# A change to a kernel

A Trainium2 kernel in Tile. Each change is traced through the code before it is run; then its result is given, and at the end why.

## The inputs

From the reference program:

~~~python
D_MODEL = 2048
BATCH = 1
SEQ = 512
DEPTH = 2
DEC_BATCH = 1
DEC_SEQ = 64
PAST_LEN = 128
CHUNK = 64
N_MIXERS = 2
N_A_LAYERS = (DEPTH + 1) // 2
N_B_LAYERS = DEPTH // 2
EPS = 1e-6
NEG_INF = -1e30
A_HEADS = 16
A_HEAD_DIM = D_MODEL // A_HEADS
A_WIDTH = A_HEADS * A_HEAD_DIM
A_LEFT_CHUNKS = 8
A_WINDOW = A_LEFT_CHUNKS * CHUNK
A_BAND = A_WINDOW + CHUNK
REL_CLIP = 128
A_SCALE = A_HEAD_DIM ** -0.5
B_HEADS = 16
B_NOPE = 128
B_ROPE = 64
B_V = 128
B_QK = B_NOPE + B_ROPE
B_Q_RANK = D_MODEL // 4
B_KV_RANK = 512
B_WIDTH = B_HEADS * B_V
B_IN = B_Q_RANK + B_KV_RANK + B_ROPE + B_WIDTH
B_SCALE = B_QK ** -0.5
ROPE_THETA = 10000.0
Q_BLOCK = 128
kernel_name = 'hybrid_chunkband_mla_streaming_step'
_drawn_inputs = setup_inputs
def setup_inputs(seed: int = 0) -> dict:
    key = jax.random.key(seed)
    ks = jax.random.split(key, 26)
    f32 = jnp.float32
    def nrm(k, shape, scale):
        return jax.random.normal(k, shape, f32) * scale
    def gain(k, shape):
        return 1.0 + 0.01 * jax.random.normal(k, shape, f32)
    a_cache = min(A_WINDOW, PAST_LEN)
    na, nb = N_A_LAYERS, N_B_LAYERS
    return {
        'x_prompt': nrm(ks[0], (BATCH, SEQ, D_MODEL), 1.0),
        'x_sample': nrm(ks[1], (DEC_BATCH, DEC_SEQ, D_MODEL), 1.0),
        'cache_a_k': nrm(ks[2], (na, DEC_BATCH, a_cache, A_HEADS, A_HEAD_DIM), 1.0),
        'cache_a_v': nrm(ks[3], (na, DEC_BATCH, a_cache, A_HEADS, A_HEAD_DIM), 1.0),
        'cache_b_ckv': nrm(ks[4], (nb, DEC_BATCH, PAST_LEN, B_KV_RANK), 1.0),
        'cache_b_krope': nrm(ks[5], (nb, DEC_BATCH, PAST_LEN, B_ROPE), 1.0),
        'a_ln': gain(ks[6], (na, D_MODEL)),
        'w_a_in': nrm(ks[7], (na, D_MODEL, 4 * A_WIDTH), D_MODEL ** -0.5),
        'a_q_norm': gain(ks[8], (na, A_HEAD_DIM)),
        'a_k_norm': gain(ks[9], (na, A_HEAD_DIM)),
        'a_rel_bias': nrm(ks[10], (na, A_HEADS, 2 * REL_CLIP + 1), 0.2),
        'w_a_out': nrm(ks[11], (na, A_WIDTH, D_MODEL), A_WIDTH ** -0.5),
        'b_ln': gain(ks[12], (nb, D_MODEL)),
        'w_b_in': nrm(ks[13], (nb, D_MODEL, B_IN), D_MODEL ** -0.5),
        'b_q_a_norm': gain(ks[14], (nb, B_Q_RANK)),
        'w_b_uq': nrm(ks[15], (nb, B_Q_RANK, B_HEADS * B_QK), B_Q_RANK ** -0.5),
        'b_kv_a_norm': gain(ks[16], (nb, B_KV_RANK)),
        'w_b_uk': nrm(ks[17], (nb, B_KV_RANK, B_HEADS * B_NOPE), B_KV_RANK ** -0.5),
        'w_b_uv': nrm(ks[18], (nb, B_KV_RANK, B_HEADS * B_V), B_KV_RANK ** -0.5),
        'b_q_nope_norm': gain(ks[19], (nb, B_NOPE)),
        'b_k_nope_norm': gain(ks[20], (nb, B_NOPE)),
        'b_q_rope_norm': gain(ks[21], (nb, B_ROPE)),
        'b_k_rope_norm': gain(ks[22], (nb, B_ROPE)),
        'w_b_out': nrm(ks[23], (nb, B_WIDTH, D_MODEL), B_WIDTH ** -0.5),
    }
def setup_inputs(seed=0):
    import zlib
    import numpy as np
    out = dict(_drawn_inputs(seed))
    spreads = {}
    factors = {'a_ln': 5.536,
     'a_q_norm': 8.0,
     'a_k_norm': 5.043,
     'a_rel_bias': 4.244,
     'b_ln': 5.72,
     'b_q_a_norm': 8.0,
     'b_kv_a_norm': 5.603,
     'b_q_nope_norm': 8.0,
     'b_k_nope_norm': 8.0,
     'b_q_rope_norm': 8.0,
     'b_k_rope_norm': 6.953,
     'cache_a_k': 8.0,
     'cache_a_v': 8.0}
    for name, (base, spread) in spreads.items():
        noise = np.random.default_rng([zlib.crc32(name.encode()), seed]).standard_normal(out[name].shape)
        drawn = base * np.exp(spread * noise) if base else spread * noise
        out[name] = __import__('jax').numpy.asarray(drawn.astype(out[name].dtype))
    for name, factor in factors.items():
        out[name] = (out[name] * factor).astype(out[name].dtype)
    return out
~~~

## The kernel

This version passes the check below.

~~~python
import numpy as np
import concourse.bass as bass
import concourse.tile as tile
from concourse import mybir
F32 = mybir.dt.float32
F32R = mybir.dt.float32r
AF = mybir.ActivationFunctionType
ALU = mybir.AluOpType
P = 128
D = 2048
KT = 16
NS = 64
NP = 512
N = NS + NP
NC = 128
NK = NC + N
PK = NC + NS
H = 16
EPS = 1e-6
BIG = 1e30
HUGE = 3e38
A_SCALE = 128 ** -0.5
B_SCALE = 192 ** -0.5
WH = 512
G_LNA, G_LNB, G_CQ, G_CKV, G_AQ, G_AK, G_QN, G_KN, G_QR, G_KR = 0, 16, 32, 36, 40, 41, 42, 43, 44, 45
N_G = 46
class Order:
    def __init__(self, slots):
        self.now = 0.0
        self.free = {t: [0.0] * n for t, n in slots.items()}
        self.streams = []
        self.count = 0
    def spawn(self, rank, gen):
        self.streams.append([rank, self.count, gen, 0.0])
        self.count += 1
        self.streams.sort(key=lambda s: s[:2])
    def ready_at(self, w):
        if w is None:
            return 0.0
        if isinstance(w, str):
            return min(self.free[w])
        if callable(w):
            return 0.0 if w() else None
        return w
    def run(self):
        while self.streams:
            at = [(self.ready_at(s[3]), s) for s in self.streams]
            at = [(t, s) for t, s in at if t is not None]
            assert at, "streams wait for each other"
            go = next((s for t, s in at if t <= self.now), None)
            if go is None:
                self.now = min(t for t, _ in at)
                continue
            try:
                go[3] = next(go[2])
            except StopIteration:
                self.streams.remove(go)
    def take(self, tag):
        f = self.free[tag]
        f[f.index(min(f))] = float("inf")
    def give(self, tag, after):
        f = self.free[tag]
        f[f.index(float("inf"))] = self.now + after
class Weights:
    def __init__(self, load, parts, ahead):
        self.load, self.parts, self.ahead = load, list(parts), ahead
        self.next, self.got = 0, []
    def prefetch(self, n):
        while len(self.got) < n and self.next < len(self.parts):
            self.got.append(self.load(*self.parts[self.next]))
            self.next += 1
    def get(self):
        self.prefetch(self.ahead + 1)
        return self.got.pop(0)
def build(tc, xT, wa_in, wa_out, wb_in, wuqk, wuqr, wuv, wb_out, kcT, vc, ckvcT, krcT, gains, rtab,
          ident, cosT, sinT, yT, kT, vT, ckvT, krT):
    nc = tc.nc
    nc.scalar.preload_act_table_set("natural_log_exp_and_others")
    with tc.manual_schedule(engines={mybir.EngineType.PE}):
        encoder(tc, xT, wa_in, wa_out, wb_in, wuqk, wuqr, wuv, wb_out, kcT, vc, ckvcT, krcT, gains, rtab,
                ident, cosT, sinT, yT, kT, vT, ckvT, krT)
def encoder(tc, xT, wa_in, wa_out, wb_in, wuqk, wuqr, wuv, wb_out, kcT, vc, ckvcT, krcT, gains, rtab,
            ident, cosT, sinT, yT, kT, vT, ckvT, krT):
    nc = tc.nc
    ACT = nc.scalar
    V = nc.vector
    od_ = Order({"mm": 2, "st": 1, "x": 2})
    def pool(name, bufs=1, side="left", space=None):
        kw = dict(name=name, bufs=bufs)
        if space is None:
            kw["side"] = side
            kw["reuse_waits"] = "tile"
        else:
            kw["space"] = space
        g = tc.tile_pool(**kw)
        return g, g.__enter__()
    def close(g):
        g.__exit__(None, None, None)
    g_d, dram = pool("dram", space=bass.MemoryType.DRAM)
    g_p, psum = pool("psum", space=bass.MemoryType.PSUM)
    g_c, cp = pool("const")
    g_w, wp = pool("weights")
    x1d = dram.tile([D, N], F32, name="x1d")
    od = dram.tile([D, N], F32, name="od")
    qrd = dram.tile([D, N], F32, name="qrd")
    def ps_of(tag, name):
        od_.take(tag)
        if tag == "x":
            return psum.tile([P, 512], F32, tag="x", bufs=2, name=name)
        return psum.tile([P, 2, 512], F32, tag=tag, bufs=2 if tag == "mm" else 1, name=name)
    def two(ap):
        return ap.rearrange("p (c n) -> p c n", c=2)
    def matmul(out, lhs, rhs, start, stop):
        n = rhs.shape[-1]
        if rhs.dtype == F32R:
            od_.now += (n / 2.4 + 3) / 1e3 if n >= 256 else 0.213
        else:
            od_.now += 4 * (max(n, 128) / 2.4 + 2) / 1e3
        nc.tensor.matmul(out, lhs, rhs, start=start, stop=stop)
    def transpose(out, in_):
        od_.now += 0.109
        nc.tensor.transpose(out=out, in_=in_, identity=idt)
    idt = cp.tile([P, P], F32, name="idt")
    gn = cp.tile([P, N_G], F32, name="gn")
    nc.gpsimd.dma_start(gn, gains)
    nc.gpsimd.dma_start(idt, ident)
    ones = cp.tile([P, P], F32R, name="ones")
    V.memset(ones.bitcast(F32), 1.0)
    blk = cp.tile([P, P], F32R, name="blk")
    V.memset(blk.bitcast(F32), 0.0)
    V.memset(blk[0:64, 0:64].bitcast(F32), 1.0)
    V.memset(blk[64:128, 64:128].bitcast(F32), 1.0)
    gs = cp.tile([P, 8], F32, name="gs")
    epst = cp.tile([P, 1], F32, name="epst")
    V.memset(epst, EPS)
    onet = cp.tile([P, 1], F32, name="onet")
    V.memset(onet, 1.0)
    def gain(col, to, factor):
        V.tensor_scalar_mul(gs[:, to:to + 1], gn[:, col:col + 1], factor)
        return gs[:, to:to + 1]
    gaq = gain(G_AQ, 0, A_SCALE / 256)
    gak = gain(G_AK, 1, -1.0 / 256)
    gqn = gain(G_QN, 2, B_SCALE / 256)
    gkn = gain(G_KN, 3, -1.0 / 256)
    gqr = gain(G_QR, 4, B_SCALE / 128)
    gkr = gain(G_KR, 5, -1.0 / 128)
    gkva = cp.tile([P, 4], F32, name="gkva")
    V.tensor_scalar_mul(gkva, gn[:, G_CKV:G_CKV + 4], -1.0 / 1024)
    def split(src, hi, lo):
        ACT.copy(hi, src)
        V.tensor_tensor(out=lo, in0=src, in1=hi.bitcast(F32), op=ALU.subtract)
    def split_g(src, col, hi, lo):
        ACT.activation(hi, src, AF.Identity, scale=col)
        V.scalar_tensor_tensor(out=lo, in0=src, scalar=col, in1=hi.bitcast(F32),
                               op0=ALU.mult, op1=ALU.subtract)
    def wload(src, name):
        raw = wp.tile([P, WH], F32, tag="wraw", bufs=3, name=name + "r")
        hi = wp.tile([P, WH], F32R, tag="whi", bufs=4, name=name + "h")
        lo = wp.tile([P, WH], F32R, tag="wlo", bufs=4, name=name + "l")
        nc.sync.dma_start(raw, src)
        split(raw, hi, lo)
        return hi, lo
    def parts_of(w2d, tiles, name, n=4):
        for m in tiles:
            for part in range(n):
                yield w2d[m * P:(m + 1) * P, part * WH:(part + 1) * WH], f"{name}{m}_{part}"
    def mm3(out, lhs, rhs, first, last):
        for j, (a, b) in enumerate(((0, 0), (0, 1), (1, 0))):
            for c in range(len(out)):
                matmul(out[c], lhs[a], rhs[c][b], start=first and j == 0, stop=last and j == 2)
    def proj(ps, ws, xs, width, nkt=KT, before=None):
        hh = width // 2
        for kt in range(nkt):
            if kt % 4 == 0:
                hi, lo = ws.get()
            if before is not None:
                yield from before(kt)
            s = slice(kt % 4 * P, kt % 4 * P + P)
            mm3([ps[:, c, :hh] for c in range(2)], (hi[:, s], lo[:, s]),
                [[x[:, c * hh:(c + 1) * hh] for x in xs[kt]] for c in range(2)], kt == 0, kt == nkt - 1)
            yield None
    def square_sum(acc, src, tp, w, first, name):
        if first:
            ACT.activation(acc, src, AF.Square)
            return
        sq = tp("sq", F32, name + "sq")[:, :w]
        ACT.activation(sq, src, AF.Square)
        V.tensor_tensor(out=acc, in0=acc, in1=sq, op=ALU.add)
    def col_sums(sq, tp, w, ones_ap, name, wait=2.0):
        sh = tp("sqh", F32R, name + "sh")[:, :w]
        sl = tp("sql", F32R, name + "sl")[:, :w]
        split(sq, sh, sl)
        h = w // 2
        yield od_.now + wait
        yield "st"
        st = ps_of("st", name + "st")
        for j, s in enumerate((sh, sl)):
            for c in range(2):
                matmul(st[:, c, :h], ones_ap, s[:, c * h:(c + 1) * h], start=j == 0, stop=j == 1)
        return st
    def squares(src, tp, w, ones_ap, name):
        sq = tp("sq", F32, name + "sq")[:, :w]
        ACT.activation(sq, src, AF.Square)
        return (yield from col_sums(sq, tp, w, ones_ap, name, L_SQ))
    def rnorm(st, n, tp, w, name, base=None, coef=None, xq=None):
        h = w // 2
        y = tp("y0", F32, name + "y")[:, :w]
        t = tp("t", F32, name + "t")[:, :w]
        plain = base is None and xq is None
        if plain:
            ACT.activation(two(y), st[:, :, :h], AF.Ln, scale=1.0 / n, bias=epst[:, 0:1])
        else:
            if base is None:
                V.tensor_scalar_add(two(xq), st[:, :, :h], n * EPS)
            else:
                xq = tp("sq", F32, name + "xq")[:, :w]
                V.scalar_tensor_tensor(out=two(xq), in0=two(base), scalar=coef, in1=st[:, :, :h],
                                       op0=ALU.mult, op1=ALU.add)
            ACT.activation(y, xq, AF.Ln, scale=1.0 / n)
        ACT.activation(y, y, AF.Exp, scale=-0.5)
        ACT.activation(t, y, AF.Square)
        if plain:
            V.scalar_tensor_tensor(out=two(t), in0=st[:, :, :h], scalar=n * EPS, in1=two(t),
                                   op0=ALU.add, op1=ALU.mult)
        else:
            V.tensor_tensor(out=t, in0=t, in1=xq, op=ALU.mult)
        od_.give("st", 5.0 if plain else 1.5)
        V.scalar_tensor_tensor(out=t, in0=t, scalar=3.0 * n, in1=y, op0=ALU.subtract, op1=ALU.mult)
        return t
    def scaled(raw, col, z):
        V.scalar_tensor_tensor(out=raw, in0=raw, scalar=col, in1=z, op0=ALU.mult, op1=ALU.mult)
    def raw_of(ps, tp, w, name):
        raw = tp("raw", F32, name)[:, :w]
        ACT.copy(two(raw), ps[:, :, :w // 2])
        od_.give("mm", 1.5)
        return raw
    def gate(ps, rs, dst, tp, name):
        V.tensor_tensor(out=two(dst), in0=ps[:, :, :288], in1=two(rs), op=ALU.mult)
        od_.give("mm", 1.5)
        u = tp("t", F32, name + "u")[:, :N]
        ACT.activation(u, dst, AF.Abs)
        ACT.activation(u, u, AF.Exp, scale=-1.0)
        ACT.activation(u, u, AF.Ln, bias=onet[:, 0:1])
        V.scalar_tensor_tensor(out=u, in0=dst, scalar=0.0, in1=u, op0=ALU.min, op1=ALU.subtract)
        ACT.activation(u, u, AF.Exp)
        V.tensor_tensor(out=dst, in0=dst, in1=u, op=ALU.mult)
    def softmax(s_ps, w, nb, pp, name):
        pr = pp.tile([P, 512], F32, tag="P", bufs=2, name=name + "P")[:, :w]
        sm = pp.tile([P, 4], F32, tag="sm", bufs=4, name=name + "sm")
        V.tensor_tensor_reduce(out=pr, in0=s_ps, in1=nb, op0=ALU.add, op1=ALU.min, scale=1.0,
                               scalar=HUGE, accum_out=sm[:, 0:1])
        od_.give("x", L_X)
        ACT.activation(pr, pr, AF.Exp, bias=sm[:, 0:1], scale=-1.0, accum_out=sm[:, 1:2])
        V.reciprocal(sm[:, 2:3], sm[:, 1:2])
        V.tensor_scalar_mul(pr, pr, sm[:, 2:3])
        return pr
    def attention(score, scored, nb, nbs, pt, vhl, vcache, vnew, sg, pp, name):
        pr, done = {}, {}
        def s_tile(i):
            yield "x"
            s = ps_of("x", f"{name}s{i}")
            if i < 0:
                score(s[:, :256], 0, 0, 256)
                pr[i] = softmax(s[:, :PK], PK, nbs, pp, name + "s")
            else:
                w = (i + 1) * P
                score(s[:, :max(w, 256)], NS + i * P, PK, max(w, 256))
                pr[i] = softmax(s[:, :w], w, nb[:, 512 - w:], pp, f"{name}{i}")
            done[i] = od_.now + L_SM
        def t_tile(i):
            yield done[i]
            yield "x"
            tps = ps_of("x", f"{name}t{i}")
            if i < 0:
                transpose(tps[:, :P], pr[i][:, :P])
                transpose(tps[:NS, P:2 * P], pr[i][:, P:PK])
                pts = pp.tile([P, 2 * P], F32, tag="pts", bufs=1, name=name + "pts")
                ACT.copy(pts[:, :P], tps[:, :P])
                V.tensor_copy(pts[:NS, P:], tps[:NS, P:2 * P])
                pr[i] = pts
            else:
                for kt in range(i + 1):
                    transpose(tps[:, kt * P:(kt + 1) * P], pr[i][:, kt * P:(kt + 1) * P])
                q0 = (i % 2) * P
                off = 2 if i < 2 else 0
                src = tps[:, :(i + 1) * P].rearrange("p (k q) -> p k q", q=P)
                hi, lo = (x[:, off:off + i + 1, q0:q0 + P] for x in pt)
                ACT.copy(hi, src)
                V.tensor_tensor(out=lo, in0=src, in1=hi.bitcast(F32), op=ALU.subtract)
            od_.give("x", L_T)
            done[i] = od_.now + L_T
        def o_tile(i):
            yield done[i]
            yield "x"
            o = ps_of("x", f"{name}o{i}")
            if i < 0:
                matmul(o[:, :P], vcache, pr[i][:, :P], start=True, stop=False)
                matmul(o[:, :P], vnew, pr[i][:NS, P:], start=False, stop=True)
                c, n = 0, NS
            else:
                nkt = i + 1
                off = 4 - nkt
                for kt in range(nkt):
                    mm3([o[:, :256]], [x(kt) for x in vhl], [[x[:, off + kt, :] for x in pt]],
                        kt == 0, kt == nkt - 1)
                c, n = NS + (i - 1) * P, 256
            V.tensor_tensor(out=sg[:, c:c + n], in0=sg[:, c:c + n], in1=o[:, :n], op=ALU.mult)
            od_.give("x", L_X)
        yield from s_tile(-1)
        yield from s_tile(0)
        yield from t_tile(-1)
        yield from s_tile(1)
        yield from t_tile(0)
        yield from o_tile(-1)
        yield from s_tile(2)
        yield from t_tile(1)
        yield from s_tile(3)
        scored()
        yield from o_tile(1)
        yield from t_tile(2)
        yield from t_tile(3)
        yield from o_tile(3)
    def make_pt(pp):
        pt = []
        for x in "hl":
            t = pp.tile([P, 4, 256], F32R, name="pt" + x)
            V.memset(t[:, 3, :P].bitcast(F32), 0.0)
            pt.append(t)
        return pt
    g_t1, t1 = pool("t1")
    g_o, op_ = pool("oa", side="right")
    g_at, ap_ = pool("atta", side="right")
    def tpa(tag, dt, name):
        return ap_.tile([P, N], dt, tag=tag, bufs=2 if tag in ("raw", "sq", "y0", "t") else 1, name=name)
    ws = Weights(wload, [p for hd in range(H) for w in range(4) for p in parts_of(wa_in, [w * H + hd], "wa")], 3)
    ws.prefetch(1)
    h, xs = [], []
    for kt in range(KT):
        x = op_.tile([P, N], F32, tag="o", bufs=16, name=f"x{kt}")
        xs.append(x)
        nc.sync.dma_start(x, xT[kt * P:(kt + 1) * P, :])
        hi = t1.tile([P, N], F32R, tag="hl", bufs=32, name=f"hh{kt}")
        lo = t1.tile([P, N], F32R, tag="hl", bufs=32, name=f"hl{kt}")
        split_g(x, gn[:, G_LNA + kt:G_LNA + kt + 1], hi, lo)
        h.append((hi, lo))
        if kt % 4 == 1:
            ws.prefetch(kt // 4 + 1)
    EX = ap_.tile([P, N], F32, name="EX")
    rs = ap_.tile([P, N], F32, name="rs")
    ptA = make_pt(ap_)
    nbA = []
    for i in range(2):
        t = ap_.tile([P, 512], F32, name=f"nbA{i}")
        V.memset(t[:, :256], 0.0)
        nbA.append(t)
    state = {"ln": False, "scored": -1, "in": False}
    o2 = [None] * H
    def stats_a():
        acc = tpa("acc", F32, "lna_acc")
        for kt in range(KT):
            square_sum(acc, xs[kt], tpa, N, kt == 0, f"lna{kt}")
        st = yield from col_sums(acc, tpa, N, ones, "lna", 20.0)
        z = rnorm(st, D, tpa, N, "lna", xq=EX)
        V.tensor_scalar_mul(rs, z, -0.5 / D)
        state["ln"] = True
    def head_a(hd):
        n_ = f"a{hd}"
        got = {}
        def qk_chain(which, ps):
            col = gak if which else gaq
            raw = raw_of(ps, tpa, N, f"{n_}raw{which}")
            if which:
                kc = ap_.tile([P, NC], F32, tag="kc", bufs=2, name=n_ + "kc")
                nc.sync.dma_start(kc, kcT[hd * P:(hd + 1) * P, :])
            yield lambda: state["ln"]
            st = yield from squares(raw, tpa, N, ones, f"{n_}{which}")
            z = rnorm(st, P, tpa, N, f"{n_}{which}", base=EX, coef=P * EPS / D)
            scaled(raw, col, z)
            yield lambda: state["scored"] >= hd - 1
            if which == 0:
                hi = ap_.tile([P, N], F32R, tag="qh", bufs=1, name=n_ + "qh")
                lo = ap_.tile([P, N], F32R, tag="ql", bufs=1, name=n_ + "ql")
                split(raw, hi, lo)
            else:
                nc.gpsimd.dma_start(kT[hd * P:(hd + 1) * P, :], raw)
                hi = ap_.tile([P, NK], F32R, tag="kh", bufs=1, name=n_ + "kh")
                lo = ap_.tile([P, NK], F32R, tag="kl", bufs=1, name=n_ + "kl")
                split(raw, hi[:, NC:], lo[:, NC:])
                split(kc, hi[:, :NC], lo[:, :NC])
            yield od_.now + L_RN
            got[which] = hi, lo
        def v_chain(ps):
            yield lambda: state["ln"]
            vt = tpa("raw", F32, n_ + "vt")
            V.tensor_tensor(out=two(vt), in0=ps[:, :, :288], in1=two(rs), op=ALU.mult)
            od_.give("mm", 1.5)
            nc.gpsimd.dma_start(vT[hd * P:(hd + 1) * P, :], vt)
            vs = ap_.tile([P, 2, P], F32, tag="vs", bufs=2, name=n_ + "vs")
            nc.sync.dma_start(vs[:, 0, :], vc[hd * P:(hd + 1) * P, :])
            yield od_.now + 2.0
            yield "x"
            tps = ps_of("x", n_ + "vts")
            transpose(tps[:NS, :P], vt[:, :NS])
            V.tensor_copy(vs[:NS, 1, :], tps[:NS, :P])
            od_.give("x", L_X)
            yield "x"
            tps = ps_of("x", n_ + "vtp")
            for i in range(4):
                transpose(tps[:, i * P:(i + 1) * P], vt[:, NS + i * P:NS + (i + 1) * P])
            vh = ap_.tile([P, 512], F32R, tag="vh", bufs=1, name=n_ + "vh")
            vl = ap_.tile([P, 512], F32R, tag="vl", bufs=1, name=n_ + "vl")
            split(tps, vh, vl)
            od_.give("x", L_T)
            got["v"] = vh, vl, vs
        def bias():
            T = ap_.tile([P, 256], F32, tag="T", bufs=2, name=n_ + "T")
            nc.sync.dma_start(T, rtab[hd * P:(hd + 1) * P, :])
            nb = nbA[hd % 2]
            nbs = ap_.tile([P, PK], F32, tag="nbs", bufs=1, name=n_ + "nbs")
            V.tensor_scalar(out=nb[:, 256:], in0=T, scalar1=T[:, 0:1], scalar2=-1.0,
                            op0=ALU.subtract, op1=ALU.mult)
            V.tensor_copy(nbs, nb[:, 256:256 + PK])
            V.memset(nb[0:64, 448:], BIG)
            return nb, nbs
        def attend():
            yield lambda: len(got) == 4
            (qh, ql), (kh, kl), (vh, vl, vs), sg = got[0], got[1], got["v"], got["g"]
            nb, nbs = bias()
            def score(out, q0, k0, n):
                mm3([out], (qh[:, q0:q0 + P], ql[:, q0:q0 + P]), [(kh[:, k0:k0 + n], kl[:, k0:k0 + n])],
                    True, True)
            def scored():
                state["scored"] = hd
            vhl = [lambda kt, t=t: t[:, kt * P:(kt + 1) * P] for t in (vh, vl)]
            yield from attention(score, scored, nb, nbs, ptA, vhl, vs[:, 0, :], vs[:NS, 1, :], sg, ap_, n_)
            oA[hd] = sg
        od_.spawn(0, attend())
        for which in (0, 1, 2, 3):
            yield "mm"
            ps = ps_of("mm", f"{n_}p{which}")
            yield from proj(ps, ws, h, N)
            if which < 2:
                od_.spawn(1, qk_chain(which, ps))
            elif which == 2:
                od_.spawn(1, v_chain(ps))
            else:
                yield lambda: state["ln"]
                sg = op_.tile([P, N], F32, tag="o", bufs=16, name=n_ + "sg")
                gate(ps, rs, sg, tpa, n_)
                got["g"] = sg
    oA = [None] * H
    def layer_a():
        for hd in range(H):
            yield from head_a(hd)
        state["in"] = True
    def heads_a(kt):
        for j in range(kt, min(kt + 3, H)):
            if o2[j] is None:
                if j > kt and oA[j] is None:
                    break
                yield lambda: oA[j] is not None
                hi = t1.tile([P, N], F32R, tag="hl", bufs=32, name=f"oh{j}")
                lo = t1.tile([P, N], F32R, tag="hl", bufs=32, name=f"ol{j}")
                split(oA[j], hi, lo)
                o2[j] = hi, lo
    wo = Weights(wload, parts_of(wa_out, range(KT), "wao"), 3)
    first = []
    def out_first_a():
        yield lambda: state["in"]
        for m in range(EARLY):
            yield "mm"
            ps = ps_of("mm", f"ao{m}")
            first.append(ps)
            yield from proj(ps, wo, o2, N, before=heads_a)
    od_.spawn(1, stats_a())
    od_.spawn(5, layer_a())
    od_.spawn(6, out_first_a())
    od_.run()
    close(g_at)
    close(g_o)
    g_x1, x1p = pool("x1", side="right")
    g_ao, aop = pool("aout", side="right")
    def tpo(tag, dt, name):
        return aop.tile([P, N], dt, tag=tag, bufs=2 if tag in ("xr", "x1", "sq") else 1, name=name)
    h = []
    acc = tpo("acc", F32, "lnb_acc")
    def out_a():
        for m in range(KT):
            xr = tpo("xr", F32, f"xr{m}")
            nc.sync.dma_start(xr, xT[m * P:(m + 1) * P, :])
            if m < EARLY:
                ps = first[m]
            else:
                yield "mm"
                ps = ps_of("mm", f"ao{m}")
                yield from proj(ps, wo, o2, N)
            x1 = tpo("x1", F32, f"x1_{m}")
            V.tensor_tensor(out=two(x1), in0=ps[:, :, :288], in1=two(xr), op=ALU.add)
            od_.give("mm", 1.5)
            nc.gpsimd.dma_start(x1d[m * P:(m + 1) * P, :], x1)
            hi = x1p.tile([P, N], F32R, tag="x1", bufs=32, name=f"bh{m}")
            lo = x1p.tile([P, N], F32R, tag="x1", bufs=32, name=f"bl{m}")
            split_g(x1, gn[:, G_LNB + m:G_LNB + m + 1], hi, lo)
            h.append((hi, lo))
            square_sum(acc, x1, tpo, N, m == 0, f"lnb{m}")
    od_.spawn(5, out_a())
    od_.run()
    close(g_t1)
    g_b, bp = pool("keepb")
    rs = bp.tile([P, N], F32, name="rsb")
    EC = bp.tile([P, N], F32, name="EC")
    cq = [(bp.tile([P, N], F32R, name=f"cqh{m}"), bp.tile([P, N], F32R, name=f"cql{m}")) for m in range(4)]
    ckv = [(bp.tile([P, NK], F32R, name=f"ckvh{m}"), bp.tile([P, NK], F32R, name=f"ckvl{m}")) for m in range(4)]
    KR = (bp.tile([P, NK], F32R, name="KRh"), bp.tile([P, NK], F32R, name="KRl"))
    sh_b, sl_b = (bp.tile([P, N], F32R, tag="sg", bufs=2, name=f"lnb_s{j}") for j in range(2))
    split(acc, sh_b, sl_b)
    close(g_ao)
    g_l, lp = pool("lat")
    def tpl(tag, dt, name):
        bufs = {"raw": 6, "sw": 1, "qrh": 1, "qrl": 1}.get(tag, 2)
        return lp.tile([P, N], dt, tag=tag, bufs=bufs, name=name)
    EX = lp.tile([P, N], F32, name="EXb")
    cos = lp.tile([P, N], F32, name="cos")
    sin = lp.tile([P, N], F32, name="sin")
    nc.gpsimd.dma_start(cos, cosT)
    nc.gpsimd.dma_start(sin, sinT)
    flag = {"ln": False, "cq": 0, "ec": False, "ckv": 0, "scored": -1, "gates": 0, "heads": 0, "rot": 0}
    gates, heads, vals = {}, {}, {}
    raws = []
    def stats_b():
        yield od_.now + 2.0
        yield "st"
        st = ps_of("st", "lnb_st")
        for j, s in enumerate((sh_b, sl_b)):
            for c in range(2):
                matmul(st[:, c, :288], ones, s[:, c * 288:(c + 1) * 288], start=j == 0, stop=j == 1)
        z = rnorm(st, D, tpl, N, "lnb", xq=EX)
        V.tensor_scalar_mul(rs, z, -0.5 / D)
        flag["ln"] = True
    def rope(x, name):
        sw = tpl("sw", F32, name + "sw")
        for j in range(4):
            i = j ^ 1
            nc.sync.dma_start(sw[j * 32:(j + 1) * 32, :], x[i * 32:(i + 1) * 32, :])
        V.tensor_tensor(out=x, in0=x, in1=cos, op=ALU.mult)
        V.tensor_tensor(out=sw, in0=sw, in1=sin, op=ALU.mult)
        V.tensor_tensor(out=x, in0=x, in1=sw, op=ALU.add)
    cq_acc = lp.tile([P, N], F32, name="cq_acc")
    ckv_acc = lp.tile([P, N], F32, name="ckv_acc")
    def q_latent(m, ps):
        raw = raw_of(ps, tpl, N, f"cqraw{m}")
        split_g(raw, gn[:, G_CQ + m:G_CQ + m + 1], *cq[m])
        square_sum(cq_acc, raw, tpl, N, m == 0, f"cq{m}")
        flag["cq"] += 1
        if m < 3:
            return
        yield lambda: flag["ln"]
        st = yield from col_sums(cq_acc, tpl, N, ones, "cq", 6.0)
        V.scalar_tensor_tensor(out=two(EC), in0=two(EX), scalar=512 * EPS / D, in1=st[:, :, :288],
                               op0=ALU.mult, op1=ALU.add)
        od_.give("st", 1.5)
        flag["ec"] = True
    def kv_latent(m, ps):
        raw = raw_of(ps, tpl, N, f"ckvraw{m}")
        raws.append(raw)
        square_sum(ckv_acc, raw, tpl, N, m == 0, f"ckv{m}")
        cc = lp.tile([P, NC], F32, tag="cc", bufs=1, name=f"cc{m}")
        nc.sync.dma_start(cc, ckvcT[m * P:(m + 1) * P, :])
        split(cc, ckv[m][0][:, :NC], ckv[m][1][:, :NC])
        if m < 3:
            return
        st = yield from col_sums(ckv_acc, tpl, N, ones, "ckv", 6.0)
        z = rnorm(st, 512, tpl, N, "ckv", base=EX, coef=512 * EPS / D)
        for j in range(4):
            scaled(raws[j], gkva[:, j:j + 1], z)
            nc.gpsimd.dma_start(ckvT[j * P:(j + 1) * P, :], raws[j])
            split(raws[j], ckv[j][0][:, NC:], ckv[j][1][:, NC:])
    def rotary_key(ps):
        raw = raw_of(ps, tpl, N, "krraw")
        st = yield from squares(raw, tpl, N, blk, "kr")
        scaled(raw, gkr, rnorm(st, 64, tpl, N, "kr", base=EX, coef=64 * EPS / D))
        rope(raw, "kr")
        nc.gpsimd.dma_start(krT, raw[:64, :])
        split(raw, KR[0][:, NC:], KR[1][:, NC:])
        cc = lp.tile([P, NC], F32, tag="cc", bufs=1, name="krc")
        nc.sync.dma_start(cc, krcT)
        split(cc, KR[0][:, :NC], KR[1][:, :NC])
    def gate_of(hd, ps, tp):
        yield lambda: flag["ln"]
        sg = bp.tile([P, N], F32, tag="sg", bufs=2, name=f"g{hd}sg")
        gate(ps, rs, sg, tp, f"g{hd}")
        gates[hd] = sg
    def latents():
        ws = Weights(wload, [p for m in (0, 1, 2, 3, 4, 5, 6, 7, 8, 9, 10) for p in parts_of(wb_in, [m], "wb")], 2)
        for m in range(11):
            yield "mm"
            ps = ps_of("mm", f"lat{m}")
            yield from proj(ps, ws, h, N)
            od_.spawn(1, q_latent(m, ps) if m < 4 else kv_latent(m - 4, ps) if m < 8 else rotary_key(ps)
                      if m == 8 else gate_of(m - 9, ps, tpl))
    def rotary_queries():
        wr = Weights(wload, parts_of(wuqr, range(8), "wr", 1), 1)
        yield lambda: flag["ec"]
        for pr in range(8):
            yield "mm"
            ps = ps_of("mm", f"r{pr}")
            yield from proj(ps, wr, cq, N, 4)
            od_.spawn(1, rotary_chain(pr, ps))
            yield lambda: flag["rot"] >= pr
    def rotary_chain(pr, ps):
        n_ = f"r{pr}"
        raw = raw_of(ps, tpl, N, n_ + "raw")
        st = yield from squares(raw, tpl, N, blk, n_)
        scaled(raw, gqr, rnorm(st, 64, tpl, N, n_, base=EC, coef=64 * EPS / 512))
        flag["rot"] += 1
        rope(raw, n_)
        hi = tpl("qrh", F32R, n_ + "hi")
        lo = tpl("qrl", F32R, n_ + "lo")
        split(raw, hi, lo)
        for j in range(2):
            a = slice(j * 64, j * 64 + 64)
            r0 = (2 * pr + j) * P
            nc.sync.dma_start(qrd[r0:r0 + 64, :], hi[a, :].bitcast(F32))
            nc.sync.dma_start(qrd[r0 + 64:r0 + 128, :], lo[a, :].bitcast(F32))
    od_.spawn(0, stats_b())
    od_.spawn(5, latents())
    od_.spawn(3, rotary_queries())
    od_.run()
    close(g_l)
    g_h, hp = pool("headsb")
    def tph(tag, dt, name):
        return hp.tile([P, NK], dt, tag=tag, bufs=2 if tag == "raw" else 1, name=name)
    mask = hp.tile([P, 512], F32, name="mask")
    V.memset(mask, 0.0)
    V.memset(mask[0:64, 448:], BIG)
    ptB = make_pt(hp)
    o2 = [None] * H
    def gates_b():
        ws = Weights(wload, parts_of(wb_in, range(11, 25), "wb"), 1)
        for hd in range(2, H):
            yield lambda: flag["heads"] >= hd - 1
            yield "mm"
            ps = ps_of("mm", f"g{hd}")
            yield from proj(ps, ws, h, N)
            od_.spawn(2, gate_of(hd, ps, tph))
        flag["gates"] = 1
    def prepare():
        order = []
        for hd in range(H):
            if hd % 2 == 0:
                order += [(wuv[hd // 2 * P:(hd // 2 + 1) * P, j * WH:(j + 1) * WH], f"wv{hd}_{j}") for j in range(2)]
            order += [(wuqk[hd * P:(hd + 1) * P, j * WH:(j + 1) * WH], f"wqk{hd}_{j}") for j in range(2)]
        ws = Weights(wload, order, 1)
        for hd in range(H):
            if hd % 2 == 0:
                yield from values(hd // 2, ws)
            yield lambda: flag["scored"] >= hd - 2
            yield "mm"
            ps = ps_of("mm", f"b{hd}q")
            yield from proj(ps, ws, cq, N, 4)
            od_.spawn(1, qk_chain(hd, 0, ps))
            yield "mm"
            ps = ps_of("mm", f"b{hd}k")
            yield from proj(ps, ws, ckv, NK, 4)
            od_.spawn(1, qk_chain(hd, 1, ps))
    def values(pr, ws):
        n_ = f"v{pr}"
        w = [ws.get(), ws.get()]
        yield lambda: flag["heads"] >= 2 * pr
        VH = hp.tile([P, 4, 256], F32R, tag="VH", bufs=1, name=n_ + "VH")
        VL = hp.tile([P, 4, 256], F32R, tag="VL", bufs=1, name=n_ + "VL")
        VS = hp.tile([P, 2, 256], F32, tag="VS", bufs=1, name=n_ + "VS")
        for blkset in ((0, 128), (192, 320, 448, 576)):
            yield "mm"
            ps = ps_of("mm", f"{n_}v{len(blkset)}")
            pv = ps.rearrange("p a (b n) -> p (a b) n", n=256)
            for j, t0 in enumerate(blkset):
                for kt in range(4):
                    mm3([pv[:, j, :]], [x[:, t0:t0 + P] for x in ckv[kt]],
                        [[x[:, kt % 2 * 256:(kt % 2 + 1) * 256] for x in w[kt // 2]]], kt == 0, kt == 3)
                    yield None
            if len(blkset) == 2:
                ACT.copy(VS[:, 0, :], pv[:, 0, :])
                V.tensor_copy(VS[:NS, 1, :], pv[:NS, 1, :])
            else:
                split(pv, VH, VL)
            od_.give("mm", 2.0)
        vals[pr] = VH, VL, VS
    got = {}
    def qk_chain(hd, which, ps):
        n_ = f"b{hd}{'qk'[which]}"
        w = NK if which else N
        raw = raw_of(ps, tph, w, n_ + "raw")
        st = yield from squares(raw, tph, w, ones, n_)
        z = rnorm(st, P, tph, w, n_, base=None if which else EC, coef=P * EPS / 512)
        scaled(raw, gkn if which else gqn, z)
        yield lambda: flag["scored"] >= hd - 1
        hi = hp.tile([P, w], F32R, tag="qk"[which] + "h", bufs=1, name=n_ + "h")
        lo = hp.tile([P, w], F32R, tag="qk"[which] + "l", bufs=1, name=n_ + "l")
        split(raw, hi, lo)
        if not which:
            qr = hp.tile([P, N], F32R, tag="QR", bufs=1, name=n_ + "QR")
            nc.gpsimd.dma_start(qr, qrd[hd * P:(hd + 1) * P, :])
            got[hd, "r"] = qr
        yield od_.now + L_RN
        got[hd, which] = hi, lo
    def attend_all():
        for hd in range(H):
            yield lambda: (hd, 0) in got and (hd, 1) in got and hd in gates and hd // 2 in vals
            yield from attend(hd)
            flag["heads"] = hd + 1
    def attend(hd):
        n_ = f"b{hd}"
        (qh, ql), (kh, kl), qr = got[hd, 0], got[hd, 1], got[hd, "r"]
        VH, VL, VS = vals[hd // 2]
        sg = gates[hd]
        def score(out, q0, k0, n):
            mm3([out], (qh[:, q0:q0 + P], ql[:, q0:q0 + P]), [(kh[:, k0:k0 + n], kl[:, k0:k0 + n])], True, False)
            matmul(out, qr[:, q0:q0 + P], KR[0][:, k0:k0 + n], start=False, stop=False)
            matmul(out, qr[:, q0:q0 + P], KR[1][:, k0:k0 + n], start=False, stop=True)
        def scored():
            flag["scored"] = hd
        c0 = (hd % 2) * P
        vhl = [lambda kt, t=t: t[:, kt, c0:c0 + P] for t in (VH, VL)]
        yield from attention(score, scored, mask, mask[:, :PK], ptB, vhl, VS[:, 0, c0:c0 + P],
                             VS[:NS, 1, c0:c0 + P], sg, hp, n_)
        if hd < H - DIRECT:
            nc.gpsimd.dma_start(od[hd * P:(hd + 1) * P, :], sg)
        else:
            yield lambda: flag["gates"]
            out_split(hd, sg)
    def out_split(kt, o):
        hi = x1p.tile([P, N], F32R, tag="x1", bufs=32, name=f"boh{kt}")
        lo = x1p.tile([P, N], F32R, tag="x1", bufs=32, name=f"bol{kt}")
        split(o, hi, lo)
        o2[kt] = hi, lo
    def reload(kt):
        o = tph("raw", F32, f"bo{kt}")[:, :N]
        nc.sync.dma_start(o, od[kt * P:(kt + 1) * P, :])
        out_split(kt, o)
    def heads_in(kt):
        for j in range(kt, min(kt + 3, H - DIRECT)):
            if o2[j] is None:
                if j > kt and flag["heads"] <= j:
                    break
                yield lambda: flag["heads"] > j
                reload(j)
        yield lambda: o2[kt] is not None
    wo = Weights(wload, parts_of(wb_out, range(KT), "wbo"), 3)
    first = []
    def out_first():
        yield lambda: flag["gates"]
        for m in range(EARLY):
            yield "mm"
            ps = ps_of("mm", f"bo{m}")
            first.append(ps)
            yield from proj(ps, wo, o2, N, before=heads_in)
    od_.spawn(0, attend_all())
    od_.spawn(3, prepare())
    od_.spawn(5, gates_b())
    od_.spawn(6, out_first())
    od_.run()
    close(g_h)
    close(g_b)
    g_bo, bo = pool("bout")
    def out_b():
        for m in range(KT):
            xr = bo.tile([P, N], F32, tag="xr", bufs=2, name=f"bxr{m}")
            nc.sync.dma_start(xr, x1d[m * P:(m + 1) * P, :])
            if m < EARLY:
                ps = first[m]
            else:
                yield "mm"
                ps = ps_of("mm", f"bo{m}")
                yield from proj(ps, wo, o2, N)
            y = bo.tile([P, N], F32, tag="y", bufs=2, name=f"by{m}")
            V.tensor_tensor(out=two(y), in0=ps[:, :, :288], in1=two(xr), op=ALU.add)
            od_.give("mm", 1.5)
            nc.gpsimd.dma_start(yT[m * P:(m + 1) * P, :], y)
    od_.spawn(5, out_b())
    od_.run()
    close(g_bo)
    close(g_x1)
    for g in (g_w, g_c, g_p, g_d):
        close(g)
DIRECT, EARLY = 2, 2
L_SQ, L_RN, L_X, L_SM, L_T = 4.0, 6.0, 1.5, 3.0, 2.0
_OUTS = [("yT", (D, N)), ("kT", (D, N)), ("vT", (D, N)), ("ckvT", (512, N)), ("krT", (64, N))]
def lay_out(x_prompt, x_sample, cache_a_k, cache_a_v, cache_b_ckv, cache_b_krope, a_ln, w_a_in, a_q_norm, a_k_norm,
            a_rel_bias, w_a_out, b_ln, w_b_in, b_q_a_norm, w_b_uq, b_kv_a_norm, w_b_uk, w_b_uv, b_q_nope_norm,
            b_k_nope_norm, b_q_rope_norm, b_k_rope_norm, w_b_out):
    c = np.ascontiguousarray
    def tiles(w, width=P):
        k, m = w.shape
        return c(np.asarray(w).reshape(k // P, P, m // width, width).transpose(2, 1, 0, 3).reshape(
            m // width * P, k // P * width))
    f = {}
    f["xT"] = c(np.concatenate([np.asarray(x_sample)[0].T, np.asarray(x_prompt)[0].T], axis=1))
    f["wa_in"] = tiles(w_a_in[0])
    f["wa_out"] = tiles(w_a_out[0])
    wb = np.asarray(w_b_in)[0]
    f["wb_in"] = tiles(np.concatenate([wb[:, :1024], wb[:, 1024:1088], wb[:, 1024:1088], wb[:, 1088:]], axis=1))
    uq = np.asarray(w_b_uq)[0].reshape(512, H, 192)
    qn = tiles(uq[:, :, :128].reshape(512, D))
    f["wuqk"] = c(np.concatenate([qn, tiles(w_b_uk[0])], axis=1))
    f["wuqr"] = tiles(uq[:, :, 128:].reshape(512, H * 64))
    f["wuv"] = tiles(w_b_uv[0], 256)
    f["wb_out"] = tiles(w_b_out[0])
    f["kcT"] = c(np.asarray(cache_a_k)[0, 0].transpose(1, 2, 0).reshape(D, NC))
    f["vc"] = c(np.asarray(cache_a_v)[0, 0].transpose(1, 0, 2).reshape(H * NC, P))
    f["ckvcT"] = c(np.asarray(cache_b_ckv)[0, 0].T)
    f["krcT"] = c(np.tile(np.asarray(cache_b_krope)[0, 0].T, (2, 1)))
    def cols(v):
        return np.asarray(v)[0].reshape(-1, P).T
    def twice(v):
        return np.tile(np.asarray(v)[0], 2)[:, None]
    f["gains"] = c(np.concatenate([cols(a_ln), cols(b_ln), cols(b_q_a_norm), cols(b_kv_a_norm), cols(a_q_norm),
                                   cols(a_k_norm), cols(b_q_nope_norm), cols(b_k_nope_norm), twice(b_q_rope_norm),
                                   twice(b_k_rope_norm)], axis=1))
    tab = np.asarray(a_rel_bias)[0]
    far = np.clip(P + np.arange(P)[:, None] - np.arange(2 * P)[None, :], -P, P) + P
    f["rtab"] = c(tab[:, far].reshape(H * P, 2 * P))
    f["ident"] = np.eye(P, dtype=np.float32)
    pos = np.concatenate([NC + np.arange(NS), np.arange(NP)]).astype(np.float32)
    inv = (10000.0 ** (-np.arange(32, dtype=np.float64) / 32)).astype(np.float32)
    ang = (pos[None, :] * inv[:, None]).astype(np.float64)
    co, si = np.cos(ang).astype(np.float32), np.sin(ang).astype(np.float32)
    f["cosT"] = c(np.concatenate([co] * 4, axis=0))
    f["sinT"] = c(np.concatenate([-si, si, -si, si], axis=0))
    return f
def kernel(**inputs):
    import concourse.bacc as bacc
    from concourse.bass_utils import run_bass_kernel_spmd
    nc = bacc.Bacc("TRN2", target_bir_lowering=False, num_devices=1)
    arrays = lay_out(**inputs)
    args = {k: nc.dram_tensor(k, a.shape, F32, kind="ExternalInput").ap() for k, a in arrays.items()}
    for k, s in _OUTS:
        args[k] = nc.dram_tensor(k, s, F32, kind="ExternalOutput").ap()
    with tile.TileContext(nc) as tc:
        build(tc, **args)
    r = run_bass_kernel_spmd(nc, [arrays], core_ids=[0]).results[0]
    def tok(a):
        return np.ascontiguousarray(a[:, :NS].T)[None], np.ascontiguousarray(a[:, NS:].T)[None]
    ys, yp = tok(r["yT"])
    ks, kp = tok(r["kT"])
    vs, vp = tok(r["vT"])
    cs, cp = tok(r["ckvT"])
    rs, rp = tok(r["krT"])
    def heads(a):
        return a.reshape(1, 1, a.shape[1], H, P)
    return yp, ys, heads(kp), heads(vp), cp[None], rp[None], heads(ks), heads(vs), cs[None], rs[None]
~~~

## The check

Each version is built for the chip and then run in the instruction-level simulator with its race detector on. The run must end, and the outputs must be finite and agree with the reference within bounds. A version can fail by a data race, a semaphore race, a deadlock, NaN or inf, wrong values, a read of memory that it has not written, or a refusal by the build. The simulator fills memory that was never written with NaN and refuses most reads of bytes that still belong to an earlier tile. Tile gives a tile its slot at its first write; tiles of one tag take their slots in the order in which the code first writes them, while other ready work may be reordered; a deadlock over slots is found when the kernel is built.

## Change 1, to the kernel above

~~~diff
--- before.py
+++ after.py
@@ -254,7 +254,7 @@
         V.reciprocal(sm[:, 2:3], sm[:, 1:2])
         V.tensor_scalar_mul(pr, pr, sm[:, 2:3])
         return pr
-    def attention(score, scored, nb, nbs, pt, vhl, vcache, vnew, sg, pp, name):
+    def attention(score, scored, nb, nbs, pt, late, pp, name):
         pr, done = {}, {}
         def s_tile(i):
             yield "x"
@@ -291,6 +291,8 @@
             done[i] = od_.now + L_T
         def o_tile(i):
             yield done[i]
+            yield lambda: late() is not None
+            vhl, vcache, vnew, sg = late()
             yield "x"
             o = ps_of("x", f"{name}o{i}")
             if i < 0:
@@ -423,17 +425,22 @@
             V.memset(nb[0:64, 448:], BIG)
             return nb, nbs
         def attend():
-            yield lambda: len(got) == 4
-            (qh, ql), (kh, kl), (vh, vl, vs), sg = got[0], got[1], got["v"], got["g"]
+            yield lambda: 0 in got and 1 in got
+            (qh, ql), (kh, kl) = got[0], got[1]
             nb, nbs = bias()
             def score(out, q0, k0, n):
                 mm3([out], (qh[:, q0:q0 + P], ql[:, q0:q0 + P]), [(kh[:, k0:k0 + n], kl[:, k0:k0 + n])],
                     True, True)
             def scored():
                 state["scored"] = hd
-            vhl = [lambda kt, t=t: t[:, kt * P:(kt + 1) * P] for t in (vh, vl)]
-            yield from attention(score, scored, nb, nbs, ptA, vhl, vs[:, 0, :], vs[:NS, 1, :], sg, ap_, n_)
-            oA[hd] = sg
+            def late():
+                if "v" not in got or "g" not in got:
+                    return None
+                vh, vl, vs = got["v"]
+                return ([lambda kt, t=t: t[:, kt * P:(kt + 1) * P] for t in (vh, vl)],
+                        vs[:, 0, :], vs[:NS, 1, :], got["g"])
+            yield from attention(score, scored, nb, nbs, ptA, late, ap_, n_)
+            oA[hd] = got["g"]
         od_.spawn(0, attend())
         for which in (0, 1, 2, 3):
             yield "mm"
@@ -638,22 +645,16 @@
     def gates_b():
         ws = Weights(wload, parts_of(wb_in, range(11, 25), "wb"), 1)
         for hd in range(2, H):
-            yield lambda: flag["heads"] >= hd - 1
+            yield lambda: flag["heads"] >= hd - GA
             yield "mm"
             ps = ps_of("mm", f"g{hd}")
             yield from proj(ps, ws, h, N)
+            yield lambda: flag["heads"] >= hd - 1
             od_.spawn(2, gate_of(hd, ps, tph))
         flag["gates"] = 1
     def prepare():
-        order = []
+        ws = Weights(wload, parts_of(wuqk, range(H), "wqk", 2), 1)
         for hd in range(H):
-            if hd % 2 == 0:
-                order += [(wuv[hd // 2 * P:(hd // 2 + 1) * P, j * WH:(j + 1) * WH], f"wv{hd}_{j}") for j in range(2)]
-            order += [(wuqk[hd * P:(hd + 1) * P, j * WH:(j + 1) * WH], f"wqk{hd}_{j}") for j in range(2)]
-        ws = Weights(wload, order, 1)
-        for hd in range(H):
-            if hd % 2 == 0:
-                yield from values(hd // 2, ws)
             yield lambda: flag["scored"] >= hd - 2
             yield "mm"
             ps = ps_of("mm", f"b{hd}q")
@@ -663,10 +664,13 @@
             ps = ps_of("mm", f"b{hd}k")
             yield from proj(ps, ws, ckv, NK, 4)
             od_.spawn(1, qk_chain(hd, 1, ps))
-    def values(pr, ws):
+    def values():
+        ws = Weights(wload, parts_of(wuv, range(8), "wv", 2), 0)
+        for pr in range(8):
+            yield lambda: flag["heads"] >= 2 * pr
+            yield from values_of(pr, [ws.get(), ws.get()])
+    def values_of(pr, w):
         n_ = f"v{pr}"
-        w = [ws.get(), ws.get()]
-        yield lambda: flag["heads"] >= 2 * pr
         VH = hp.tile([P, 4, 256], F32R, tag="VH", bufs=1, name=n_ + "VH")
         VL = hp.tile([P, 4, 256], F32R, tag="VL", bufs=1, name=n_ + "VL")
         VS = hp.tile([P, 2, 256], F32, tag="VS", bufs=1, name=n_ + "VS")
@@ -706,24 +710,27 @@
         got[hd, which] = hi, lo
     def attend_all():
         for hd in range(H):
-            yield lambda: (hd, 0) in got and (hd, 1) in got and hd in gates and hd // 2 in vals
+            yield lambda: (hd, 0) in got and (hd, 1) in got
             yield from attend(hd)
             flag["heads"] = hd + 1
     def attend(hd):
         n_ = f"b{hd}"
         (qh, ql), (kh, kl), qr = got[hd, 0], got[hd, 1], got[hd, "r"]
-        VH, VL, VS = vals[hd // 2]
-        sg = gates[hd]
         def score(out, q0, k0, n):
             mm3([out], (qh[:, q0:q0 + P], ql[:, q0:q0 + P]), [(kh[:, k0:k0 + n], kl[:, k0:k0 + n])], True, False)
             matmul(out, qr[:, q0:q0 + P], KR[0][:, k0:k0 + n], start=False, stop=False)
             matmul(out, qr[:, q0:q0 + P], KR[1][:, k0:k0 + n], start=False, stop=True)
         def scored():
             flag["scored"] = hd
-        c0 = (hd % 2) * P
-        vhl = [lambda kt, t=t: t[:, kt, c0:c0 + P] for t in (VH, VL)]
-        yield from attention(score, scored, mask, mask[:, :PK], ptB, vhl, VS[:, 0, c0:c0 + P],
-                             VS[:NS, 1, c0:c0 + P], sg, hp, n_)
+        def late():
+            if hd // 2 not in vals or hd not in gates:
+                return None
+            VH, VL, VS = vals[hd // 2]
+            c0 = (hd % 2) * P
+            return ([lambda kt, t=t: t[:, kt, c0:c0 + P] for t in (VH, VL)], VS[:, 0, c0:c0 + P],
+                    VS[:NS, 1, c0:c0 + P], gates[hd])
+        yield from attention(score, scored, mask, mask[:, :PK], ptB, late, hp, n_)
+        sg = gates[hd]
         if hd < H - DIRECT:
             nc.gpsimd.dma_start(od[hd * P:(hd + 1) * P, :], sg)
         else:
@@ -756,6 +763,7 @@
             first.append(ps)
             yield from proj(ps, wo, o2, N, before=heads_in)
     od_.spawn(0, attend_all())
+    od_.spawn(2, values())
     od_.spawn(3, prepare())
     od_.spawn(5, gates_b())
     od_.spawn(6, out_first())
@@ -783,7 +791,7 @@
     close(g_x1)
     for g in (g_w, g_c, g_p, g_d):
         close(g)
-DIRECT, EARLY = 2, 2
+DIRECT, EARLY, GA = 2, 2, 2
 L_SQ, L_RN, L_X, L_SM, L_T = 4.0, 6.0, 1.5, 3.0, 2.0
 _OUTS = [("yT", (D, N)), ("kT", (D, N)), ("vT", (D, N)), ("ckvT", (512, N)), ("krT", (64, N))]
 def lay_out(x_prompt, x_sample, cache_a_k, cache_a_v, cache_b_ckv, cache_b_krope, a_ln, w_a_in, a_q_norm, a_k_norm,
~~~

### Trace

**Step 1. Hunks in order.**
- `attention` takes `late` in place of `vhl, vcache, vnew, sg`. `o_tile` gains a wait on `late()`, placed before its `yield "x"`.
- Layer A `attend` starts on `0 in got and 1 in got`. It touches tags `P`, `pts`, `nbs`, `T`, `sm`, the fixed `ptA`, `nbA`, and PSUM `x`.
- `gates_b` projects at `heads >= hd - GA`, then waits `heads >= hd - 1` before spawning `gate_of`. It touches PSUM `mm`, tag `sg` and, through its own `Weights`, the tags `wraw`, `whi` and `wlo`.
- `prepare` gets its own `Weights` over `wuqk`. `values` becomes a rank 2 stream with `Weights(..., 0)`. Both touch tags `wraw` (3), `whi` (4), `wlo` (4), and `values` also `VH/VL/VS`.
- Layer B `attend_all` waits for q and k only, and `late` reads `vals` and `gates`.
- `GA = 2` is added.

**Step 2. Does `o_tile` hold an `x` bank while it waits for `late()`?** The `yield lambda: late() is not None` stands before `yield "x"`. Every `s_tile` gives its `x` in `softmax`, and every `t_tile` gives its own at the end. So `v_chain`, which needs `x` for its transposes, can still take one. No wait cycle arises over `x`.

**Step 3. Layer A, can head hd+1 overrun head hd?** Attends of two heads are separate rank 0 streams. Head hd+1's q and k are published after `state["scored"] >= hd` and then `yield od_.now + L_RN`, 6 us past `scored()` at time T. After T, head hd runs `o_tile(1)`, `t_tile(2)` and `t_tile(3)`. `done[3]` is T+3, and the `x` gives are 1.5 to 2 us, so `t_tile(3)` is written by about T+4.
- `P` (2 slots): both last readers precede hd+1's first softmax at T+6.
- `ptA`: `o_tile(3)` is ready near T+6 and has the lower count. Head hd+1's first `ptA` write is `t_tile(0)`, at least 3 us after its score. Old values are read first.
- `pts`, `nbs`: last read before `scored()`.
- `nbA[hd % 2]` alternates, and head hd-2 is finished.
- `vh` (1 slot): head hd+1's `v_chain` follows three projections of 11.8 us after head hd's gate, so `o_tile(3)` of hd is already written.

In practice the limit is looser still, since q of hd+1 needs its own projection first.

**Step 4. Layer A operands and names.** `oA[hd] = got["g"]` runs after `o_tile(3)`, whose `late()` required `"g"`. The tiles are the same ones as before, so `heads_a` sees the finished product.

**Step 5. Layer B, a `mm` bank held by `gates_b`.** Once a projection ends, `gates_b` keeps one of the two `mm` slots until `heads >= hd - 1`. Head progress needs q, k and values, each of which takes one `mm` and gives it back (`raw_of`, or `od_.give("mm", 2.0)`). One slot is enough. `sg` (2 slots): `gate_of(hd)` is spawned only when head hd-2 is complete, with its store to `od` written. At the tail, head 14 waits on `flag["gates"]`, which needs `heads >= 14`, true by then.

**Step 6. Layer B, `VH/VL/VS` (1 slot).** `values_of(pr)` follows `heads >= 2 * pr`, so all readers of the earlier pair are written. `late` tests both `vals` and `gates`. This holds.

**Step 7. How many weight tiles are alive at once against `whi`/`wlo` with 4 slots?** `get()` runs `prefetch(ahead + 1)` and pops one.
- `prepare`, ahead 1: two alive during a projection (current and next), one alive when parked.
- `gates_b`, ahead 1: two alive mid-projection, the last part included since the next head's part is prefetched; one when parked.
- `values`, ahead 0: `[ws.get(), ws.get()]` loads two, both used throughout `for j ... for kt in range(4)` through `w[kt // 2]`.

With `gates_b` parked the sum is 1+1+2 = 4, which fits. With it mid-projection the sum is 1+2+2 = 5. In the old code the prefetched `wqk` was written after both `wv` tiles and used after them. In the new code the last written of the five is `wv{pr}_1`.

**Step 8. What happens with five?** Slots hold `g_a`, `g_b`, `p_b`, `wv_0`. The split writing `wv_1` must wait for a release. The tensor engine order is fixed by `manual_schedule(engines={PE})`. `values` has rank 2 and its `yield None` is always ready, so within one block set its matmuls run unbroken ahead of ranks 3 and 5. At `kt = 2` PE needs `wv_1`. `g_a`'s last matmul, `p_b`'s and `wv_0`'s `j = 1` uses all stand later in the same PE order. PE waits for `wv_1`, and `wv_1` waits for PE: a cycle.

**Step 9. Does the state occur? First trip.** At pr = 0 `values` goes first with nothing else loaded: two tiles, released by about 7.9 us. This trip is safe.

**Step 10. Second trip, by the `Order` clock.** Head 0's q and k and head 1's q and k are projected from 8 to about 22 us. `gates_b` starts head 2 near 22. Attend 0 begins near 25 (k's chain plus 6), `scored` is near 34, and it ends near 41. From 34, `prepare` (rank 3) projects head 2 for about 7 us, so gate 2 ends near 42. Gate 3 is then allowed (`heads >= 1`) and needs 11.8 us of PE. Attend 1 (41 to 56) takes about 7 us, and `prepare` for head 3 takes over near 50. At `heads = 2`, near 56, gate 3 is about half done.

`values` now loads `wv1_0`, `wv1_1` on top of two gate tiles and one or two `wqk` tiles: five or six.

**Step 11. Escape?** If `prepare` also holds the second `mm`, `values` waits for it, and `gates_b` may finish a part in the 1.5 us gap. That part's release would then let `wv1_1` in. This saves a particular trip only by luck. The wake recurs for pr = 2 to 7, with the lowest ranked stream usually in mid-projection. The old guard kept both `wv` tiles ahead of the `wqk` prefetch in one stream; that order is gone.

**Step 12. Weighing.** Data flow, `x`, `mm`, `P` and `sg` close. The weight slots do not: three streams share four slots, and a high-rank stream bursts on the last written tile. The times are estimates, so a lucky interleaving remains possible. The forecast is a slot deadlock, found at build.

Verdict before the run: it deadlocks (chance of passing: 27 in 100).

### Result

The version deadlocked.

~~~text
DeadlockException: Deadlock detected!
Tile b3qQR_16582 (needed by I-16583, InstDMACopy from kernel.py::707) is waiting for a slot of tag 'QR' of pool 'headsb' (bufs=1); all of that tag's slots are held by b2qQR_16257.
Tile wv1_1h_16367 (needed by I-16370, InstTensorCopy from kernel.py::150) is waiting for a slot of tag 'whi' of pool 'weights' (bufs=4); all of that tag's slots are held by wb12_1h_16180, wb12_2h_16322, wqk3_1h_16265, wv1_0h_16361.
Tile wqk4_1r_16665 (needed by I-16668, InstDMACopy from kernel.py::160) is waiting for a slot of tag 'wraw' of pool 'weights' (bufs=3); all of that tag's slots are held by wb12_3r_16536, wqk4_0r_16554, wv1_1r_16366.
If the tiles on a line above must be live at the same time, raise bufs= for their tag or give some of them another tag.
  line 847, in kernel: with tile.TileContext(nc) as tc:
~~~

## Trying a fix

Steps 7 and 8: wv1_1h is the fifth tile; whi's four slots hold wb12_1h, wb12_2h, wqk3_1h, wv1_0h. Both prefetches must go, leaving 1+1+2; out_first, whose four prefetched tiles could then starve wqk15_1, must wait for head 15's key. The QR and wraw lines follow.

~~~diff
--- before.py
+++ after.py
@@ -644,5 +644,5 @@
     o2 = [None] * H
     def gates_b():
-        ws = Weights(wload, parts_of(wb_in, range(11, 25), "wb"), 1)
+        ws = Weights(wload, parts_of(wb_in, range(11, 25), "wb"), 0)
         for hd in range(2, H):
             yield lambda: flag["heads"] >= hd - GA
@@ -654,5 +654,5 @@
         flag["gates"] = 1
     def prepare():
-        ws = Weights(wload, parts_of(wuqk, range(H), "wqk", 2), 1)
+        ws = Weights(wload, parts_of(wuqk, range(H), "wqk", 2), 0)
         for hd in range(H):
             yield lambda: flag["scored"] >= hd - 2
@@ -757,5 +757,5 @@
     first = []
     def out_first():
-        yield lambda: flag["gates"]
+        yield lambda: flag["gates"] and (H - 1, 1) in got
         for m in range(EARLY):
             yield "mm"
~~~

Gates, prepare and values now hold at most 1+1+2 weight tiles, which four slots fit without more SBUF. The new wait on (15, 1) also places out_first after scored() of head 14, so reload cannot need a raw slot while both raws of head 15 wait for that score. Nothing before the end of this phase needs out_first, so no wait cycle is added. A tight order over another tag of headsb remains the main risk; passing is likely. Chance of passing: 77 in 100.

The patched version passed the check.

The run confirms that the three edits together close the slot cycle; no chip ran them. The patch cures the fault and keeps the three streams. It gives up the prefetch in `gates_b` and `prepare`, and `out_first` starts later. No run tested an edit alone, so "Both prefetches must go" and the need for the wait on `(15, 1)` are unproven. The "four prefetched tiles" of `out_first` are one in use and three ahead.

## Why change 1 failed

The rule that decides the case comes from the check text and the message: a tile gets its slot at its first write, in code order within its tag, and a tag has only its `bufs`. A tile written last but needed first in the PE order fixed by `manual_schedule` cannot wait for holders whose last matmuls stand behind its own.

Before the change one list in `prepare` loaded both `wv` tiles ahead of the prefetched `wqk`. A fifth tile could still be written, but it was one needed later than the tiles that had to release a slot.

On a chip. The build stops while the instructions are being ordered, so no program exists and nothing reaches a chip.

The trace in hindsight. The forecast was right, and step 8 decided it. Step 7's sum 1+2+2 = 5 recounts correctly, and so do step 9's 7.9 us (72 matmuls of about 0.110 us) and the 11.8 us of a gate projection (96 of 0.123 us). Step 7's sum of four "With `gates_b` parked" holds only while `prepare` is parked too; with `prepare` in mid-projection its own counts give five. Steps 10 and 11 rested on estimated times. The result settles both doubts: the stop comes on the second trip of `values`, with gate 3 in mid-projection, one `wqk` tile alive and no lucky gap. Step 5 weighed `mm` and `sg` for `gates_b`, and step 7's count left out `out_first`, whose `wo` draws on the same weight slots and whose `reload` draws on tag `raw`. It may start as soon as `gates` is set, a guard that change 1 left as it was while `gates` itself came to be set sooner after head 13. The patched version closes that guard, but no run showed a fault there.

To carry over. When a change splits one prefetch list into several streams that share a tag, add up every stream's live and prefetched tiles at its worst moment against `bufs`. If the sum exceeds `bufs`, check whether the last tile written is needed earlier in the fixed PE order than the matmuls that release the others.
